# A change to a kernel

A Trainium2 kernel in Tile. Each change is traced through the code before it is run; then its result is given, and at the end why.

## The inputs

From the reference program:

~~~python
D_MODEL = 1024
BATCH = 1
SEQ = 1024
DEPTH = 2
N_MIXERS = 2
N_META = 16
POOL_WINDOWS = (2, 4, 8, 16)
N_POOL_GROUPS = len(POOL_WINDOWS)
POOL_GC = D_MODEL // N_POOL_GROUPS
HEAD_DIM = 64
N_HEADS = D_MODEL // (2 * HEAD_DIM)
V_DIM = 2 * HEAD_DIM
Q_BLOCK = 128
N_BUCKETS = 32
MAX_DISTANCE = 128
D_FF = ((8 * D_MODEL + 3 * 256 - 1) // (3 * 256)) * 256
N_POOL_LAYERS = (DEPTH + 1) // 2
N_ATTN_LAYERS = DEPTH // 2
RMS_EPS = 1e-6
NEG_INF = -1e30
kernel_name = "hybrid_pool_diffattn_swiglu"
_drawn_inputs = setup_inputs
def setup_inputs(seed: int = 0) -> dict:
    key = jax.random.key(seed)
    ks = jax.random.split(key, 20)
    f32 = jnp.float32
    nrm = lambda k, s, sc: jax.random.normal(k, s, f32) * sc
    D, F = D_MODEL, D_FF
    return {
        "x": nrm(ks[0], (BATCH, SEQ, D), 1.0),
        "meta_tokens": nrm(ks[1], (N_META, D), 1.0),
        "rel_bias": nrm(ks[2], (N_BUCKETS, N_HEADS), 0.5),
        "mix_norm_g": 1.0 + nrm(ks[3], (DEPTH, D), 0.05),
        "ffn_norm_g": 1.0 + nrm(ks[4], (DEPTH, D), 0.05),
        "pool_w": nrm(ks[5], (N_POOL_LAYERS, N_POOL_GROUPS, POOL_GC, POOL_GC), POOL_GC ** -0.5),
        "pool_scale": 1.0 + nrm(ks[6], (N_POOL_LAYERS, D), 0.1),
        "attn_w_qkv": nrm(ks[7], (N_ATTN_LAYERS, D, 3 * D), D ** -0.5),
        "attn_w_o": nrm(ks[8], (N_ATTN_LAYERS, D, D), D ** -0.5),
        "lambda_q1": nrm(ks[9], (N_ATTN_LAYERS, HEAD_DIM), 0.1),
        "lambda_k1": nrm(ks[10], (N_ATTN_LAYERS, HEAD_DIM), 0.1),
        "lambda_q2": nrm(ks[11], (N_ATTN_LAYERS, HEAD_DIM), 0.1),
        "lambda_k2": nrm(ks[12], (N_ATTN_LAYERS, HEAD_DIM), 0.1),
        "subln_g": 1.0 + nrm(ks[13], (N_ATTN_LAYERS, V_DIM), 0.05),
        "ffn_w_gate": nrm(ks[14], (DEPTH, D, F), D ** -0.5),
        "ffn_w_up": nrm(ks[15], (DEPTH, D, F), D ** -0.5),
        "ffn_w_down": nrm(ks[16], (DEPTH, F, D), F ** -0.5),
        "final_norm_g": 1.0 + nrm(ks[17], (D,), 0.05),
    }
def setup_inputs(seed=0):
    import zlib
    import numpy as np
    out = dict(_drawn_inputs(seed))
    spreads = {}
    factors = {}
    for name, (base, spread) in spreads.items():
        noise = np.random.default_rng([zlib.crc32(name.encode()), seed]).standard_normal(out[name].shape)
        drawn = base * np.exp(spread * noise) if base else spread * noise
        out[name] = __import__('jax').numpy.asarray(drawn.astype(out[name].dtype))
    for name, factor in factors.items():
        out[name] = (out[name] * factor).astype(out[name].dtype)
    return out
~~~

## The kernel

This version passes the check below. Parts that the changes do not touch are left out, as marked.

~~~python
import math
from contextlib import ExitStack, nullcontext
import numpy as np
import concourse.bass as bass
import concourse.tile as tile
from concourse import mybir
F32 = mybir.dt.float32
F32R = mybir.dt.float32r
AF = mybir.ActivationFunctionType
ALU = mybir.AluOpType
AX = mybir.AxisListType
P = 128
D = 1024
KT = D // P
N_META = 16
SEQ = 1024
L = SEQ + N_META
F = 2816
FT = F // P
NH = 8
HD = 64
WC = (348, 348, 344)
C0 = (0, 348, 696)
NCH = 3
WMAX = 348
XW = 384
HALO = 16
BANDW = P + HALO
# ... lines 29 to 35 stand in the diff
OUTS = ({0: 0, 2: 1, 4: 3, 6: 5, 7: 7}, PAIRS, PAIRS)
JOB = 6
NPRE = 3
EARLY = 4
HALF = 512
OFF1 = {1: 0, 2: 512, 0: 768}
W1 = {1: 512, 2: 256, 0: 256}
NT = 6
NRING = 5
PLAN = [1, 0, 1, 2, 1, 0, 2, 13]
PLANB = [4, 3, 2, 6, 0, 3, 2, 1]
PLAN6 = [1, 5, 1, 2, 1, 13, 1, 1]
PLAN6B = [3, 2, 0, 4, 0, 0, 3, 3]
PLAN7 = [3, 4, 1, 1, 0, 2, 10, 0]
PLAN7B = [8, 1, 4, 7, 0, 9, 1, 3]
KB = 116
NKB = 9
NBUCK = 32
# ... lines 54 to 59 left out
VCOLS = {"mix0": 0, "ffn0": 8, "mix1": 16, "ffn1": 24, "fin": 32, "pscale": 40, "subg": 48}
PACE = {1: (1, 0.75, 1, 1, 0.7), 2: (4, 1, 1, 1.5, 0.7)}
ORD = {getattr(mybir.EngineType, n) for n in ("PE","Activation","DVE","Pool",)}
def kblocks(n):
    return [(b, min(KB, L - b * KB)) for b in range(-(-n // KB))]
def drain(*gens):
    gens = list(gens)
    while gens:
        for g in list(gens):
            if next(g, gens) is gens:
                gens.remove(g)
def fill(gen, n):
    for _ in range(n):
        next(gen, None)
def weave(main, side):
    debt = 0.0
    for lead in side:
        debt += lead or 0.0
        while debt >= 1.0:
            next(main, None)
            debt -= 1.0
def seq(*gens):
    for g in gens:
        yield from g
class Trunk:
    def __init__(self, ctx, tc, ap):
        self.ctx, self.tc, self.nc, self.ap = ctx, tc, tc.nc, ap
        nc = self.nc
        self.const = ctx.enter_context(tc.tile_pool(name="const", bufs=1))
        self.xnp = ctx.enter_context(tc.tile_pool(name="xnp", bufs=6))
# ... lines 90 to 96 stand in the diff
        c = self.const
        self.ident = c.tile([P, P], F32, name="ident")
        self.ones = c.tile([P, P], F32, name="ones")
        self.vec = c.tile([P, 49], F32, name="vec")
        self.eps = c.tile([P, 1], F32, name="eps")
        self.flip = c.tile([P, P], F32, name="flip")
        nc.vector.memset(self.ones, 1.0)
        nc.vector.memset(self.eps, EPS)
        self.hs = None
        self.pre = {0: {"w": {}}}
    def gcol(self, nm, k):
        o = VCOLS[nm] + k
        return self.vec[:, o : o + 1]
    def psb(self, nm):
        return self.psB.tile([P, 512], F32, tag="b", name=nm)
    def psa(self, nm):
        return self.psA.tile([P, 2, 512], F32, tag="a", name=nm)
    def slot(self, i, dt, nm):
        return self.keep.tile([P, 3 * WMAX], dt, tag=f"d{i}", name=nm)
    def small(self, dt, nm):
        return self.keep.tile([P, WMAX], dt, tag="ah", bufs=7, name=nm)
    def fetch_w(self, src, pool, nm, tag, raw=None):
# ... lines 119 to 122 left out
    def split_w(self, raw, pool, nm, tag, eng=None, pieces=1):
# ... lines 124 to 128 left out
        else:
            wh = pool.tile([P, D], F32R, tag=f"{tag}h", name=f"{nm}_h")
            wl = pool.tile([P, D], F32R, tag=f"{tag}l", name=f"{nm}_l")
        nc.scalar.copy(wh, raw)
        step = D // pieces
        for o in range(0, D, step):
            sl = slice(o, o + step)
            eng.tensor_tensor(wl[:, sl], raw[:, sl], wh[:, sl].bitcast(F32), op=ALU.subtract)
        return wh, wl
    def load_w(self, src, pool, nm, tag, eng=None, pieces=1):
        return self.split_w(*self.fetch_w(src, pool, nm, tag), eng, pieces)
    def mm3(self, out, w, x, first, last, skip=False):
        nc = self.nc
        wh, wl = w
        xh, xl = x
        nc.tensor.matmul(out, wh, xh, start=first, stop=False, skip_group_check=skip)
        nc.tensor.matmul(out, wh, xl, start=False, stop=False, skip_group_check=skip)
        nc.tensor.matmul(out, wl, xh, start=False, stop=last, skip_group_check=skip)
# ... lines 147 to 153 stand in the diff
        late = []
        for k in range(KT):
            if ys:
                next(ys)
# ... lines 158 to 167 stand in the diff
                terms.append(sq)
            elif k:
                eng = nc.vector if (ys and k > LASTPOOL) or (w > WMAX and k % 2) else nc.gpsimd
                def add(eng=eng, acc=acc, x=(acc if n else prev), sq=sq):
                    eng.tensor_tensor(acc[:, :w], x[:, :w], sq[:, :w], op=ALU.add)
                if ys and eng is nc.vector:
                    late.append(add)
                else:
                    add()
                n = 1
            else:
                n = 0
            prev = sq
        for _ in range(lag):
            yield
        if ys:
# ... lines 184 to 190 stand in the diff
    def rstd_tail(self, out, terms, w, nm, wide=False, ps=None):
        nc = self.nc
        acc = terms[0]
        if wide:
            pair = self.psa(f"msr_{nm}")
# ... lines 196 to 209 stand in the diff
                src = st[:n, 2, c0:c1]
                nc.vector.tensor_reduce(src, ps[:n, : nt * ncol].rearrange("p (i j) -> p j i", j=ncol)[:, c0:c1, :], op=ALU.add, axis=AX.X)
            nc.scalar.activation(st[:n, 0, c0:c1], src, AF.Sqrt, bias=self.eps[:n], scale=1.0 / D)
            nc.vector.reciprocal(st[:n, 1, c0:c1], st[:n, 0, c0:c1])
        yield
# ... lines 215 to 220 stand in the diff
        out = {}
        drain(self.rstd_gen(out, h, a, b, nm, lag))
        return out[nm]
    def norm_gen(self, out, h, c, a, b, g, nm, lag=9, npool=3, acc=None, wide=False, ps=None):
        nc = self.nc
        w = b - a
        o = {}
        yield from self.rstd_gen(o, h, a, b, nm, lag, wide) if acc is None else self.rstd_tail(o, acc, w, nm, wide, ps)
        r = o[nm]
        yield
        xh = self.xnp.tile([P, KT, XW], F32R, tag="xx", name=f"xh_{nm}")
        xl = self.xnp.tile([P, KT, XW], F32R, tag="xx", name=f"xl_{nm}")
        for k in range(KT):
            t = self.tp.tile([P, WMAX], F32, tag="xt", bufs=3, name=f"xt_{nm}_{k}")
            nc.vector.scalar_tensor_tensor(t[:, :w], h[:, k, a:b], self.gcol(g, k), r[:, :w], op0=ALU.mult, op1=ALU.mult)
            nc.scalar.copy(xh[:, k, a:b], t[:, :w])
            eng = nc.gpsimd if (k % 2 == 1 and k // 2 < npool) else nc.vector
            eng.tensor_tensor(xl[:, k, a:b], t[:, :w], xh[:, k, a:b].bitcast(F32), op=ALU.subtract)
            yield
        out[c] = (xh, xl)
    def norm_split(self, h, c, a, b, g, nm, lag=9, npool=3):
        out = {}
        drain(self.norm_gen(out, h, c, a, b, g, nm, lag, npool))
        return out[c]
    def new_h(self, nm, cs=range(NCH)):
        pools = (self.keep, self.keep, self.hp2)
        return [pools[c].tile([P, KT, WMAX], F32, tag=f"h{c}", name=f"h{c}_{nm}") for c in cs]
    def open_ffn_pools(self, ctx):
        tc = self.tc
        self.fp = ctx.enter_context(tc.tile_pool(name="fp", bufs=7, reuse_waits="tile"))
        self.tp = ctx.enter_context(tc.tile_pool(name="tp", bufs=2, reuse_waits="tile"))
        self.hp2 = ctx.enter_context(tc.tile_pool(name="hp2", bufs=1, reuse_waits="tile"))
    def band_setup(self, mx, raw):
        nc = self.nc
        zero = self.tp.tile([P, WMAX], F32, tag="xt", bufs=3, name="zero")[:, :ZPAD]
# ... lines 256 to 263 left out
            g = slice(2 * j, 2 * j + 2)
            nc.vector.tensor_copy(body[:, g, :BANDW], raw[j][:, : 2 * BANDW].rearrange("p (g n) -> p g n", g=2))
        self.bt0 = []
        for g in range(4):
            d = raw[g // 2][:, 2 * BANDW + (g % 2) * HALO : 2 * BANDW + (g % 2) * HALO + HALO]
            nm = f"bt0_{g}"
            t = self.fp.tile([P, WMAX], F32R, tag="al", name=nm) if g % 2 else self.small(F32R, nm)
            nc.gpsimd.tensor_copy(t[:, HALO:256], body[:, g, HALO:256].bitcast(F32))
            nc.gpsimd.tensor_copy(t[:, :HALO], d)
            nc.gpsimd.tensor_tensor(self.bdl[:, g, :], d, t[:, :HALO].bitcast(F32), op=ALU.subtract)
            self.bt0.append(t)
    def tok_tile(self, c):
        n = WC[c] + (HALO if c else 0)
        return self.xnp.tile([P, 3, D], F32, tag="xx", name=f"tr_{c}"), [min(P, n - P * j) for j in range(3)]
    def tok_load(self, c, tok, order=(0, 1, 2)):
        nc, ap = self.nc, self.ap
        lead = HALO if c else 0
        xl, rows = tok
# ... lines 282 to 287 stand in the diff
        nc = self.nc
        xh = self.xnp.tile([P, 3, D], F32R, tag="xx", name=f"th_{c}")
        xl = self.xnp.tile([P, 3, D], F32R, tag="xx", name=f"tl_{c}")
        st = [self.tp.tile([P, 3], F32, tag="tst", bufs=6, name=f"tst_{c}_{j}") for j in range(3)]
        def stat(j):
            r = rows[j]
            nc.scalar.activation(xl[:r, j, :], raw[:r, j, :], AF.Square, accum_out=st[j][:r, 0:1])
            nc.scalar.activation(st[j][:r, 1:2], st[j][:r, 0:1], AF.Sqrt, bias=self.eps[:r], scale=1.0 / D)
            nc.vector.reciprocal(st[j][:r, 2:3], st[j][:r, 1:2])
        def hi(j, eng):
            r = rows[j]
            rs = st[j][:r, 2:3]
            src = raw[:r, j, :]
            if eng is nc.scalar:
                nc.scalar.activation(xh[:r, j, :], src, AF.Copy, scale=rs)
            else:
                eng.tensor_scalar(xh[:r, j, :], src, rs, None, op0=ALU.mult)
        def lo(j):
            r = rows[j]
            nc.vector.scalar_tensor_tensor(xl[:r, j, :], raw[:r, j, :], st[j][:r, 2:3], xh[:r, j, :].bitcast(F32), op0=ALU.mult, op1=ALU.subtract)
        return xh, xl, stat, hi, lo
    def pool_mm(self, c, ps, k, t, j, start, stop):
        xh, xl, rows = t
# ... lines 311 to 314 left out
        r = rows[j]
# ... lines 316 to 321 left out
        xh, xl, _ = t
        g, fs = k // 2, slice(k * P, k * P + P)
        self.nc.tensor.matmul(ps[:, :HALO], xh[:, 0, fs], self.bdl[:, g, :], start=False, stop=False)
    def pool_split(self, c, ps, ks, pp):
        nc = self.nc
        w = WC[c]
        for k in ks:
            ph = self.small(F32R, f"ph_{c}_{k}")
            nc.scalar.activation(ph[:, :w], ps[k][:, :w], AF.Copy, scale=self.gcol("mix0", k))
            pl = self.fp.tile([P, WMAX], F32R, tag="al", name=f"pl_{c}_{k}")
            pp[k] = ph[:, :w], pl[:, :w]
        for k in ks:
            ph, pl = pp[k]
            nc.vector.scalar_tensor_tensor(pl, ps[k][:, :w], self.gcol("mix0", k), ph.bitcast(F32), op0=ALU.mult, op1=ALU.subtract)
    def pool_out(self, c, m, pp, pw):
# ... lines 337 to 340 left out
        for kk in range(2):
            ww = [t[:, (m // 2) % 2, kk, (m % 2) * P : (m % 2) * P + P] for t in wv]
            self.mm3(ps[:, :w], ww, pp[kk], kk == 0, kk == 1)
        self.nc.vector.scalar_tensor_tensor(h[:, m, :w], ps[:, :w], self.gcol("pscale", m), h[:, m, :w], op0=ALU.mult, op1=ALU.add)
    def start(self, mx, tok, raw_band, pw, pre, nxt, load_rest):
        nc = self.nc
        w = WC[0]
        h = self.hs[0]
        rows = tok[1]
        xh, xl, stat, hi, lo = self.tok_tools(0, *tok)
        t = (xh, xl, rows)
        th1, tl1, stat1, hi1, lo1 = self.tok_tools(1, *nxt)
        self.band_setup(mx, raw_band)
        dm = self.psb("warm")
        for _ in range(NWARM):
            nc.tensor.matmul(dm[:, :P], self.ones, self.ones, start=True, stop=True)
        stat(1)
        hi(1, nc.vector)
# ... lines 359 to 366 stand in the diff
        done = {"gu": {}, "d": {}}
        def gate_up(f, i):
            done["gu"].setdefault(f, []).append(self.split_w(*pre["gu"][f][0][i], nc.gpsimd))
        ps = [self.psb(f"pl_0_{k}") for k in range(4)]
        for i in range(2):
            p2 = self.psa(f"pl_0_{4 + 2 * i}")
            ps += [p2[:, 0, :], p2[:, 1, :]]
        for j in (1, 0, 2):
            jobs = [list(self.pool_mm(0, ps[k], k, t, j, j == 1, j == 2)) for k in range(KT)]
            for i in range(2):
                for k in range(KT):
                    jobs[k][i]()
            if j == 0:
                for k in range(KT):
                    self.pool_edge(ps[k], k, t)
        acc = self.tp.tile([P, WMAX], F32, tag="acc", bufs=3, name="acc_f00")
        terms = [acc]
        pp, sqs = {}, {}
# ... lines 385 to 389 left out
        def square(g):
            for m in (2 * g, 2 * g + 1):
                sq = sqs[m] = self.tp.tile([P, WMAX], F32, tag="sq", bufs=4, name=f"sq_f00_{m}")
                nc.scalar.activation(sq[:, :w], h[:, m, :w], AF.Square)
                if m > NPRE:
                    if m % 2:
                        nc.vector.tensor_tensor(sq[:, :w], sqs[m - 1][:, :w], sq[:, :w], op=ALU.add)
                        terms.append(sq)
                elif m:
                    nc.gpsimd.tensor_tensor(acc[:, :w], (acc if m > 1 else sqs[0])[:, :w], sq[:, :w], op=ALU.add)
        def pl1(ks, j, start, stop):
            for k in ks:
                for mm in self.pool_mm(1, ps1[k], k, t1, j, start, stop):
# ... lines 403 to 406 left out
        def norm():
            ng.append(self.norm_gen(out, h, 0, 0, w, "ffn0", "f00", acc=terms, ps=ms[0]))
            next(ng[0])
        t1 = (th1, tl1, nxt[1])
# ... lines 411 to 415 left out
        steps = {
            "s0": lambda: split(0, 1), "s2": lambda: split(2, 3), "s4": lambda: split(4, 5), "s6": lambda: split(6, 7),
            "m0": lambda: mixed(0), "m1": lambda: mixed(1), "m2": lambda: mixed(2), "m3": lambda: mixed(3),
            "q0": lambda: square(0), "q1": lambda: square(1), "q2": lambda: square(2), "q3": lambda: square(3),
            "t0": lambda: stat1(0), "t1": lambda: stat1(1), "t2": lambda: stat1(2),
            "h0": lambda: hi1(0, V), "h1": lambda: hi1(1, V), "h2": lambda: hi1(2, V),
            "l0": lambda: lo1(0), "l1": lambda: lo1(1), "l2": lambda: lo1(2),
            "g00": lambda: gate_up(0, 0), "g01": lambda: gate_up(0, 1), "g10": lambda: gate_up(1, 0), "g11": lambda: gate_up(1, 1),
            "o": open_banks, "p1": lambda: pl1(ps1, 1, True, False), "p0": lambda: pl1(ps1, 0, False, False), "p2": lambda: pl1(ps1, 2, False, True),
            "a0": lambda: sums(0), "a1": lambda: sums(1), "a2": lambda: sums(2),
            "n": norm, "r": lambda: next(ng[0]), "x": load_rest,
        }
        for nm in START.split():
            steps[nm]()
        ng = ng[0]
        drain(ng)
# ... lines 432 to 434 left out
        return pw, out[0], t1, ps1
    def mix_gen(self, c, tok, pw, terms, lead, rate, given):
        nc = self.nc
        acc = terms[0]
# ... lines 439 to 452 left out
        def square(g):
            for m in (2 * g, 2 * g + 1):
                sq = self.tp.tile([P, WMAX], F32, tag="sq", bufs=4, name=f"sq_f0{c}_{m}")
                nc.scalar.activation(sq[:, :w], h[:, m, :w], AF.Square)
                if m > 5:
                    terms.append(sq)
                elif m:
                    nc.gpsimd.tensor_tensor(acc[:, :w], (acc if m > 1 else pp["sq"])[:, :w], sq[:, :w], op=ALU.add)
                pp["sq"] = sq
# ... lines 462 to 473 left out
    def ffn(self, l, xn, rng, done, head=None, hook=None, tailhook=None, nf=2, pre=None, begin=None, cs=range(NCH)):
# ... lines 475 to 477 left out
        def phase_a(f, c, g, u, by_k=False):
# ... lines 479 to 488 left out
            st = self.tp.tile([P, WMAX], F32, tag="silu", bufs=3, name=f"s_{l}_{f}_{c}")
            nc.scalar.activation(st[:, :w], ps[:, 0, :w], AF.Silu)
            at = st
            nc.vector.tensor_tensor(at[:, :w], ps[:, 1, :w], st[:, :w], op=ALU.mult)
            ah = self.small(F32R, f"ah_{l}_{f}_{c}")
            al = self.fp.tile([P, WMAX], F32R, tag="al", name=f"al_{l}_{f}_{c}")
# ... lines 495 to 515 left out
        for j, fs in enumerate(chunks):
# ... lines 517 to 522 left out
            if first:
# ... lines 524 to 528 left out
                if True:
                    for n, c in enumerate(cs):
                        main = seq(*[phase_a(f, c, *ws[f], True) for f in fs], phase_b(j, fs, c))
                        if head and n + 1 < NCH:
                            weave(main, head(n + 1))
                        drain(main)
                if hook:
                    hook()
            elif j == 1:
                self.nd = 0
                tw = self.twist0(xn)
                run = seq(*[phase_a(f, c, *ws[f]) for c in (1, 0, 2) for f in fs])
                while not next(tw):
                    fill(run, 3)
                while not next(tw):
                    fill(run, 2)
                drain(run)
            elif last:
                drain(self.down0(j - 1, acts), tw)
                for f in fs:
                    load_d(f)
                aa = [seq(*[phase_a(f, c, *ws[f]) for f in fs]) for c in cs]
                drain(seq(aa[0], aa[1], phase_b(j, fs, cs[0])))
                drain(seq(phase_b(j, fs, cs[1], range(HOLD)), aa[2], phase_b(j, fs, cs[1], range(HOLD, KT))), done(cs[0]))
                tailhook(1)
                drain(phase_b(j, fs, cs[2]), done(cs[1]))
                tailhook(0)
                drain(done(cs[2]))
                tailhook(2)
            else:
                sg = {}
                drain(self.gate0(j, xn, sg))
                drain(self.down0(j - 1, acts))
                drain(self.up0(j, xn, sg, acts))
# ... lines 563 to 568 left out
    def unit0(self, src, nm):
        t = self.ring0(nm)
        hi, lo = t[:, :HALF], t[:, HALF:]
# ... lines 572 to 577 left out
    def t0(self, nm):
        tags = ("silu", "sq", "acc", "xt", "sq", "silu", "acc", "xt", "sq", "silu", "acc", "xt", "sq")
        self.nt0 = getattr(self, "nt0", -1) + 1
        tag = tags[self.nt0 % len(tags)]
        return self.tp.tile([P, WMAX], F32, tag=tag, bufs=4 if tag == "sq" else 3, name=nm)
    def twist0(self, xn):
        V = self.nc.vector
        rows = [self.slot(i, F32R, f"tw_{i}") for i in range(8)]
        def row(i):
            return rows[i // 3][:, i % 3 * WMAX : i % 3 * WMAX + WMAX]
        T = self.T0 = {(n, hl, k): row((n - 1) * 8 + hl * 4 + k) for n in (1, 2, 3) for hl in range(2) for k in range(4)}
        for k in range(4):
            for hl in range(2):
                T[4, hl, k] = xn[1][hl][:, k, :WMAX]
        def part(j, i, k):
            return [xn[j][hl][:, 4 * i + k, :WMAX].bitcast(F32) for hl in range(2)]
        def pair(n, k):
            return [T[n, hl, k] for hl in range(2)]
        def diff(nm, a, b, op=ALU.subtract):
            d, e = self.t0(f"{nm}d"), self.t0(f"{nm}e")
# ... lines 598 to 601 left out
        def more(nm, a, b, op):
            d = self.t0(f"{nm}d")
# ... lines 604 to 606 left out
        for k in range(4):
# ... lines 608 to 611 left out
            t2 = more(f"u2_{k}", b11, t3, ALU.add)
            self.split(t2, *pair(2, k))
            yield
            t1 = diff(f"u1_{k}", b12, b11)
            self.split(t1, *pair(1, k))
# ... lines 617 to 627 left out
    def wino0(self, p, nm, src, xn, use):
        nc, ap = self.nc, self.ap
        V, G = nc.vector, nc.gpsimd
        held = {}
        def hold(i, j, b):
            t = held[i, j] = self.t0(f"c{nm}0_{p}_{i}{j}")
# ... lines 634 to 639 left out
        A = {(i + 1, k + 1): raw[i][:, k * HALF : k * HALF + HALF] for i in range(2) for k in range(2)}
        w2 = WC[2]
        xw = self.psa(f"xw_{nm}0_{p}")
        X, W = (xw[:, i, :WMAX] for i in range(2))
# ... lines 644 to 663 left out
        Y = bank("y0")[:, :WMAX]
# ... lines 665 to 681 left out
        Z = bank("z0")[:, :WMAX]
# ... lines 683 to 689 left out
    def gate0(self, p, xn, s):
        def use(i, j, t):
            if j == 2:
                d = self.t0(f"s2_{p}_{i}")[:, : WC[2]]
# ... lines 694 to 697 left out
        yield from self.wino0(p, "g", "gate", xn, use)
    def up0(self, p, xn, s, acts):
        nc = self.nc
        def use(i, j, t):
            d = s.pop((i, j)) if j == 2 else t
            nc.vector.tensor_tensor(d, t, d if j == 2 else s.pop((i, j)), op=ALU.mult)
            ah = self.small(F32R, f"ah0_{p}_{i}_{j}")[:, : WC[j]]
            al = self.fp.tile([P, WMAX], F32R, tag="al", name=f"al0_{p}_{i}_{j}")[:, : WC[j]]
            self.split(d, ah, al)
            acts[2 * p + i, j] = (ah, al)
        yield from self.wino0(p, "u", "up", xn, use)
    def down0(self, p, acts):
# ... lines 710 to 712 left out
        for q in range(2):
            u = [self.unit0(raw[i][:, q * HALF : q * HALF + HALF], f"d0_{p}_{q}{i}") for i in range(2)]
# ... lines 715 to 724 left out
    def setup_bias(self):
# ... lines 726 to 730 left out
        with tc.tile_pool(name="su", bufs=1) as su:
# ... lines 732 to 744 left out
            pr = su.tile([P, 2, HD], F32, name="pr")
            nc.vector.tensor_tensor(pr[:, 0, :], lv[:, 0, :], lv[:, 1, :], op=ALU.mult)
            nc.vector.tensor_tensor(pr[:, 1, :], lv[:, 2, :], lv[:, 3, :], op=ALU.mult)
            sm = su.tile([P, 2], F32, name="sm")
            nc.vector.tensor_reduce(sm, pr, op=ALU.add, axis=AX.X)
# ... lines 750 to 752 left out
            nc.vector.tensor_scalar(self.subg, self.gcol("subg", 0), 1.0 - LAMBDA_INIT, None, op0=ALU.mult)
# ... lines 754 to 762 left out
    def attn_prep(self, h):
        s = self.pre.pop(h, {"w": {}})
        pl = self.ap_pool
        def new(i, n):
            nm = f"qk{i}_{h}"
            t = pl.tile([P, L], F32R, tag=f"qk{i}", name=nm) if h % 2 else self.slot(i, F32R, nm)
            return t[:, :n]
        for m in range(2):
            s["qs", m] = new(m, SEQ)
            s["kd", m] = new(2 + m, L)
        s["kl"] = new(6, L)
        c = 1 - h % 2
        v = self.keep.tile([P, KT, WMAX], F32R, tag=f"h{c}", name=f"vhl_{h}").rearrange("p k n -> p (k n)")
        s["vhl"] = v[:KB, : NKB * 2 * P].rearrange("p (b n) -> p b n", n=2 * P)
# ... lines 777 to 780 left out
    def proj_step(self, h, s, xn, step):
# ... lines 782 to 797 left out
        if wi == 0:
            o -= N_META
            sc = HD ** -0.5
            for m in range(2):
# ... lines 802 to 804 left out
                nc.vector.scalar_tensor_tensor(q[oth, o : o + w], ps[own, :w], sc, q[own, o : o + w].bitcast(F32), op0=ALU.mult, op1=ALU.subtract)
# ... lines 806 to 820 left out
    def v_split(self, h, s, c):
# ... lines 822 to 824 left out
        for i, (kb, rows) in enumerate(kblocks(L)[3 * c : 3 * c + 3]):
            nc.tensor.transpose(pt[:rows, i, :], vt[:, i * KB : i * KB + rows], self.ident)
        full = 3 if c < 2 else 2
        parts = [(0, full, KB)] + ([(2, 3, L - 8 * KB)] if c == 2 else [])
        for i0, i1, rows in parts:
            vh = s["vhl"][:rows, 3 * c + i0 : 3 * c + i1, 0:P]
            vl = s["vhl"][:rows, 3 * c + i0 : 3 * c + i1, P : 2 * P]
            nc.scalar.copy(vh, pt[:rows, i0:i1, :])
            nc.vector.tensor_tensor(vl, pt[:rows, i0:i1, :], vh.bitcast(F32), op=ALU.subtract)
# ... lines 834 to 843 left out
    def scores(self, h, s, i):
# ... lines 845 to 863 left out
        def score(out, m, ka, kb, low):
            if low:
                nc.tensor.matmul(out, qz[m], s["kl"][:, ka:kb], start=False, stop=True)
            else:
                nc.tensor.matmul(out, s["qs", m][:, qsl], s["kd", m][:, ka:kb], start=True, stop=False)
# ... lines 869 to 881 left out
        if nseg == 1:
            tail = t[:, :, w - bw : w]
            nc.vector.tensor_tensor(tail, tail, bias.unsqueeze(1).to_broadcast([P, 2, bw]), op=ALU.add)
            nc.vector.tensor_reduce(negm, t[:, :, :w], op=ALU.max, axis=AX.X, negate=True)
        for m in (1, 0):
            nm = negm[:, m : m + 1]
            if nseg == 2:
                tail = main[m][:, nseg - 1, w - bw : w]
                nc.vector.tensor_tensor(tail, tail, bias, op=ALU.add)
# ... lines 891 to 900 left out
            if k0:
                s2 = self.sp.tile([P, 1], F32, tag="s2", bufs=2, name=f"s2_{h}_{m}")
                nc.scalar.activation(e[:, :k0], ovf[m], AF.Exp, bias=nm, accum_out=s2)
                nc.vector.tensor_tensor(sm, sm, s2, op=ALU.add)
            nc.vector.reciprocal(rs[:, m : m + 1], sm)
            if m:
                nc.vector.tensor_tensor(rs[:, 1:2], rs[:, 1:2], self.lam, op=ALU.mult)
                nc.gpsimd.tensor_scalar(e[:, :n], e[:, :n], rs[:, 1:2], 1.0, op0=ALU.mult, op1=ALU.mult)
            E[m] = e
        nc.vector.scalar_tensor_tensor(E[0][:, :n], E[0][:, :n], rs[:, 0:1], E[1][:, :n], op0=ALU.mult, op1=ALU.subtract)
        nb = -(-n // KB)
        end = min(nb * KB, L)
# ... lines 913 to 915 left out
    def flip_a(self, h, i, a):
# ... lines 917 to 919 left out
        ah = self.ap_pool.tile([KB, NKB, P], F32R, tag="ath", bufs=1, name=f"ath_{h}_{i}")
        al = self.ap_pool.tile([KB, NKB, P], F32R, tag="atl", bufs=1, name=f"atl_{h}_{i}")
        for b0 in range(0, len(bl), 4):
            grp = bl[b0 : b0 + 4]
            pt = self.psb(f"at_{h}_{i}_{b0}").rearrange("p (b n) -> p b n", n=P)
            for j, (kb, rows) in enumerate(grp):
                nc.tensor.transpose(pt[:rows, j, :], a[:, kb * KB : kb * KB + rows], self.ident)
            rows = grp[0][1]
            assert all(r == rows for _, r in grp)
            hv = ah[:rows, b0 : b0 + len(grp), :]
            nc.scalar.copy(hv, pt[:rows, : len(grp), :])
            nc.vector.tensor_tensor(al[:rows, b0 : b0 + len(grp), :], pt[:rows, : len(grp), :], hv.bitcast(F32), op=ALU.subtract)
        return ah, al
    def attend(self, h, s, i, aa, o8, ssq):
# ... lines 934 to 938 left out
        def full(j):
            kb, rows = bl[j]
            nc.tensor.matmul(po[:, : 2 * P], ah[:rows, kb, :], s["vhl"][:rows, kb, :], start=j == 0, stop=j == nl)
        for j in range(nl):
            full(j)
        for kb, rows in bl:
            nc.tensor.matmul(po[:, :P], al[:rows, kb, :], s["vhl"][:rows, kb, :P], start=False, stop=False)
# ... lines 946 to 950 left out
    def finish_head(self, h, o8, ssq):
# ... lines 952 to 956 left out
        nc.gpsimd.tensor_tensor(o8, o8, r8.unsqueeze(2).to_broadcast([P, 8, P]), op=ALU.mult)
        return o8
    def store_head(self, h, o8, ox, rng):
        nc = self.nc
        for j in range(2):
# ... lines 962 to 970 left out
            for p0, p1, hv, lv in pieces:
                src = pt[:, p0 - lo : p1 - lo]
                nc.scalar.activation(hv, src, AF.Copy, scale=self.subg)
                nc.vector.scalar_tensor_tensor(lv, src, self.subg, hv.bitcast(F32), op0=ALU.mult, op1=ALU.subtract)
# ... lines 975 to 982 left out
    def part8(self, t, hl, k):
        o = k * HALF if k < 6 else (2 * hl + k - 6) * HALF
        return (t[0][hl] if k < 6 else t[1][0])[:, o : o + HALF]
    def load_ox(self, j, t, h0, h1):
        lo = HALF * j
        for hl in range(2):
            for a, b in ((h0, min(h1, 6)), (max(h0, 6), h1)):
                if a < b:
                    src = self.odram[a:b, hl, :, lo : lo + HALF].rearrange("h p n -> p h n")
                    o = a * HALF if a < 6 else (2 * hl + a - 6) * HALF
                    dst = t[0][hl] if a < 6 else t[1][0]
                    self.nc.sync.dma_start(dst[:, o : o + (b - a) * HALF].rearrange("p (h n) -> p h n", n=HALF).bitcast(F32), src)
    def wo_early_gen(self, oxs, ws):
        nc = self.nc
        q = HALF // 2
# ... lines 998 to 1015 left out
    def attention(self, xn, rng):
        tc = self.tc
        self.odram = tc.dram_tile((NH, 2, P, SEQ), F32, name="odram")
        with tc.tile_pool(name="att", bufs=1, reuse_waits="tile") as apool, tc.tile_pool(name="att_s", bufs=4, reuse_waits="tile") as sp:
# ... lines 1020 to 1035 left out
            for h in range(NH):
                nxt = None
                if h + 1 < NH:
# ... lines 1039 to 1042 left out
                    plan = PLAN
                    after = PLANB
                    if h == NH - 2:
# ... lines 1046 to 1048 left out
                        plan, after = PLAN6, PLAN6B
                    filler = self.proj_gen(h + 1, nxt, xn, order)
                    if h == NH - 2:
                        filler = seq(filler, self.wo_early_gen(ox, ws))
                else:
                    plan, after = PLAN7, PLAN7B
                o8 = apool.tile([P, 8, P], F32, tag="o8", bufs=2, name=f"o8_{h}")
                ssq = sp.tile([P, 8], F32, tag="ssq", bufs=2, name=f"ssq_{h}")
                for i in range(8):
                    n = plan[i]
# ... lines 1059 to 1134 left out
    def tt(self, nm, dt=F32):
        return self.tmp.tile([P, HALF], dt, tag="t", name=nm)
    def norm_half(self, j, g, nm, out):
# ... lines 1138 to 1140 left out
        for k in range(KT):
            sq = self.tt(f"sq_{nm}_{k}")
            nc.scalar.activation(sq, h[:, k, :], AF.Square)
            if k % 4 == 0:
                accs.append(sq)
            else:
                eng = nc.vector if k > 3 else nc.gpsimd
                eng.tensor_tensor(accs[-1], accs[-1], sq, op=ALU.add)
# ... lines 1149 to 1157 left out
        pr = self.psb(f"mr_{nm}")
        for i in range(4):
            nc.tensor.matmul(pr[:, i * P : i * P + P], st[:, 1, i : i + 1].to_broadcast([P, P]), self.ident, start=True, stop=True)
        r = self.tt(f"r_{nm}")
        nc.scalar.copy(r, pr)
# ... lines 1163 to 1166 left out
        for k in range(KT):
            t = self.tt(f"xt_{nm}_{k}")
            nc.vector.scalar_tensor_tensor(t, h[:, k, :], self.gcol(g, k), r, op0=ALU.mult, op1=ALU.mult)
# ... lines 1170 to 1174 left out
    def split(self, src, hi, lo, eng=None):
        self.nc.scalar.copy(hi, src)
        (eng or self.nc.vector).tensor_tensor(lo, src, hi.bitcast(F32), op=ALU.subtract)
    def unit(self, src, nm, pool=None, tag="u", eng=None, f2=False):
        t = (pool or self.ring).tile([P, 2, HALF], F32R, tag=tag, name=nm)
        hi, lo = t[:, 0, :], t[:, 1, :]
# ... lines 1181 to 1190 left out
    def twist_gen(self, x):
# ... lines 1192 to 1195 left out
        def diff(nm, a, b, op=ALU.subtract, eng=V):
# ... lines 1197 to 1206 left out
        tq = {(n, hl): self.tq.tile([P, 4, HALF], F32R, tag=f"T{n}{hl}", name=f"T{n}{hl}") for n, hl in ((3, 1), (2, 0), (2, 1), (1, 0), (1, 1))}
        self.T = {}
        for k in range(4):
# ... lines 1210 to 1212 left out
            o = (4 + k % 2) * HALF
            self.T[3, 0, k] = x[k // 2][1][0][:, o : o + HALF]
        def pair(n, k):
            return [self.T[n, hl, k] for hl in range(2)]
        for k in range(4):
# ... lines 1218 to 1221 left out
            t2 = more(f"t2_{k}", b11, t3)
            self.split(t2, *pair(2, k))
            yield
            t1 = diff(f"t1_{k}", b12, b11)
            self.split(t1, *pair(1, k))
# ... lines 1227 to 1236 left out
    def acts1(self, ps, f, lo, w, s, ah, al):
# ... lines 1238 to 1240 left out
        nc.vector.tensor_tensor(st[:, :w], ps[:, 1, :w], st[:, :w], op=ALU.mult)
        self.split(st[:, :w], ah[:, s, lo : lo + w], al[:, s, lo : lo + w])
    def plain_up(self, f, x, lo, w, gu, s, a):
        j, o = divmod(lo, HALF)
# ... lines 1245 to 1252 left out
    def gu_units(self, f, nm, late=None):
        ap = self.ap
        raw = self.raw2([ap["gate"][FT + f], ap["up"][FT + f]], f"raw_{nm}")
        return [[self.unit(raw[:, g, i * HALF : i * HALF + HALF], f"{nm}_{g}{i}", *((late, f"e{g}{i}") if late and g + i else ())) for i in range(2)] for g in range(2)]
    def wino(self, p, nm, src, x, use):
        nc, ap = self.nc, self.ap
        V, G = nc.vector, nc.gpsimd
        held = {}
        def hold(i, j, b):
            if nm == "u" and i == j == 1:
                t = self.actp.tile([P, HALF], F32, tag="ex", name=f"c{nm}_{p}_{i}{j}")
# ... lines 1264 to 1272 left out
        A = {(i + 1, k + 1): raw[:, i, k * HALF : k * HALF + HALF] for i in range(2) for k in range(2)}
# ... lines 1274 to 1315 left out
    def new_a(self, p):
        return [self.actp.tile([P, 2, 2 * HALF], F32R, tag=f"a{i}", name=f"a{i}_{p}") for i in "hl"]
    def gate_gen(self, p, x, s):
# ... lines 1319 to 1321 left out
        yield from self.wino(p, "g", "gate", x, use)
    def up_gen(self, p, x, s, a):
        def use(i, j, t):
            self.nc.vector.tensor_tensor(t, t, s.pop((i, j)), op=ALU.mult)
            self.split(t, *(v[:, i, j * HALF : j * HALF + HALF] for v in a))
        yield from self.wino(p, "u", "up", x, use)
# ... lines 1328 to 1338 left out
    def down_gen(self, p, a):
        raw = self.down_raw(p)
        for q in range(4):
            u = self.down_unit(p, raw, q)
            for e in range(2):
                m = 2 * q + e
                for lo in (0, HALF):
                    ps = self.psb(f"yd_{p}_{m}_{lo}")
                    self.down_mm(ps, u, e, a, lo, HALF, (0, 1), True, True)
                    self.down_add(m, lo, HALF, ps)
                yield
    def down_chunk(self, p, us, a, lo, w):
        for m in range(KT):
            ps = self.psb(f"yd_{p}_{m}_{lo}")[:, :w]
            self.down_mm(ps, us[m // 2], m % 2, a, lo, w, (0, 1), True, True)
            self.down_add(m, lo, w, ps)
            yield
    def down_last(self, p, us, a, lo, w):
        ps = [self.psa(f"yd_{p}_0_{lo}")[:, 0, :w]] + [self.psb(f"yd_{p}_{m}_{lo}")[:, :w] for m in range(1, 5)]
        for m in range(5):
            self.down_mm(ps[m], us[m // 2], m % 2, a, lo, w, (0,), True, False)
        yield a[0][:, 1, lo:]
        for m in range(KT):
            if m > 4:
                ps.append(self.psb(f"yd_{p}_{m}_{lo}")[:, :w])
                self.down_mm(ps[m], us[m // 2], m % 2, a, lo, w, (0,), True, False)
            self.down_mm(ps[m], us[m // 2], m % 2, a, lo, w, (1,), False, True)
            self.down_add(m, lo, w, ps[m])
            yield
    def final_rstd(self, c, ro, ys=None, extra=None):
        nc = self.nc
        w, o = W1[c], OFF1[c]
        h = self.H[:, :, o : o + w]
        for _ in self.rstd_gen(ro, h, 0, w, f"fin{c}", FINLAG[c], c == 1, ys, extra):
            if ys:
                for k in (1, 4, 6):
                    nc.scalar.activation(h[:, k, :], h[:, k, :], AF.Copy, scale=self.gcol("fin", k))
            yield
    def final_out(self, c, ro, pk=()):
        nc, ap = self.nc, self.ap
# ... lines 1379 to 1390 stand in the diff
            yield
    def layer1(self, ox, ws, part):
        nc, tc, ap = self.nc, self.tc, self.ap
        NP = FT // 2
        with ExitStack() as right, ExitStack() as left:
            with tc.using_default_side("right"):
                hp = right.enter_context(tc.tile_pool(name="hp", bufs=1, reuse_waits="tile"))
                self.tmp = right.enter_context(tc.tile_pool(name="tmp", bufs=NT, reuse_waits="tile"))
            self.H = H = hp.tile([P, KT, 2 * HALF], F32, name="H")
            self.hh = [H[:, :, j * HALF : j * HALF + HALF] for j in range(2)]
            for j in range(2):
                nc.sync.dma_start(self.hh[j], self.hdram[:, :, N_META + j * HALF : N_META + j * HALF + HALF])
            x = {}
            wr = []
            for i in range(2):
                t = self.keep.tile([P, KT, WMAX], F32R, tag=f"h{i}", name=f"wor_{i}").rearrange("p k n -> p (k n)")
                raw = self.wp.tile([P, D], F32, tag="raw", bufs=2, name=f"raw_wor_{i}")
                nc.sync.dma_start(raw, ap["wo2"][i])
# ... lines 1409 to 1412 left out
            drain(self.wo_last(ox[0], wr))
            n0 = self.norm_half(0, "ffn1", "f10", x)
            drain(self.wo_gen(list(range(4, KT)) + list(range(4)), ox[1], ws, part), n0)
# ... lines 1416 to 1419 left out
            self.z = [self.actp.tile([P, HALF], F32, tag=f"z{i}", name=f"z{i}") for i in range(4)]
# ... lines 1421 to 1423 left out
            def plain(j, f):
                if f not in gu:
                    gu[f] = self.gu_units(f, f"c{f}{j}")
                yield from self.plain_up(f, x, j * HALF, HALF, gu[f], f % 2, a)
            def paced(gen, side, step):
                for n, _ in enumerate(gen):
                    if n % step == step - 1 and side:
                        if next(side[0], True):
                            side.clear()
            drain(seq(plain(0, 0), plain(0, 1)), n1)
# ... lines 1434 to 1436 left out
            tw = self.twist_gen(x)
            paced(seq(plain(1, 1), plain(1, 0)), [tw], 4)
            paced(self.down_gen(0, a), [tw], 2)
            a = self.new_a(1)
            one = [tw]
            paced(seq(plain(1, 2), plain(1, 3)), one, 4)
            while one and not next(tw):
                pass
            del gu[2]
            paced(seq(plain(0, 3), plain(0, 2)), [tw], 3)
            for p in range(2, NP - 1):
                s = {}
                drain(self.gate_gen(p, x, s))
                drain(self.down_gen(p - 1, a))
                a = self.new_a(p)
                drain(self.up_gen(p, x, s, a))
            p = NP - 1
            drain(tw)
# ... lines 1455 to 1461 stand in the diff
            down = self.down_gen(p - 1, prev)
            drain(aa(0, 1))
            drain(down)
            drain(aa(0, 2))
            drain(aa(0, 0))
            gu[1] = self.gu_units(2 * p + 1, "e1", late)
            raw = self.down_raw(p)
            us = [self.down_unit(p, raw, q, late, f"d{q}") for q in range(4)]
            drain(aa(1, 1))
            drain(self.down_chunk(p, us, a, OFF1[1], W1[1]))
            ro = {}
            drain(seq(aa(1, 2), self.down_chunk(p, us, a, OFF1[2], W1[2])), self.final_rstd(1, ro))
# ... lines 1474 to 1484 stand in the diff
    def run(self):
        nc, tc, ap = self.nc, self.tc, self.ap
        full = [(0, w) for w in WC]
        tail = [(N_META, WC[0]), (0, WC[1]), (0, WC[2])]
        self.hdram = hdram = tc.dram_tile((P, KT, L), F32, name="hdram")
        with ExitStack() as fctx:
            self.open_ffn_pools(fctx)
            self.hs = self.new_h("0", (0,))
            def load_x(c):
                src = ap["x"][:, KT * C0[c] : KT * (C0[c] + WC[c])].rearrange("p (k n) -> p k n", k=KT)
                for k0 in (0, 4):
                    nc.sync.dma_start(self.hs[c][:, k0 : k0 + 4, : WC[c]], src[:, k0 : k0 + 4, :])
            warm = self.warm = self.const.tile([P, 1], F32, name="warm")
            nc.scalar.activation(warm, self.eps, AF.Sqrt)
            mctx = ExitStack()
            mx = mctx.enter_context(tc.tile_pool(name="mx", bufs=1, reuse_waits="tile"))
            nc.sync.dma_start(self.vec, ap["vecs"])
            tok = {0: self.tok_tile(0)}
            self.tok_load(0, tok[0], (1,))
            raw_band = []
            for j in range(2):
                t = self.tp.tile([P, WMAX], F32, tag="silu", bufs=3, name=f"raw_band{j}")
# ... lines 1507 to 1541 left out
            def head(c):
                w = WC[c]
                acc = self.tp.tile([P, WMAX], F32, tag="acc", bufs=3, name=f"acc_f0{c}")
                terms = [acc]
# ... lines 1546 to 1558 left out
                for n, _ in enumerate(self.norm_gen(xn0, self.hs[c], c, 0, w, "ffn0", f"f0{c}", acc=terms)):
# ... lines 1560 to 1563 left out
            def done(c):
                yield from self.norm_gen(xn1, self.hs[c], c, 0, WC[c], "mix1", f"m1{c}", wide=c > 0)
# ... lines 1566 to 1569 left out
        ox, ws, part = self.attention(xn1, tail)
# ... lines 1571 to 1606 left out
def kernel(**inputs):
    import concourse.bacc as _bacc
    from concourse.bass_utils import run_bass_kernel_spmd as _run
# ... lines 1610 to 1614 left out
    xt = xtok.T.reshape(KT, P, L).transpose(1, 0, 2)
# ... lines 1616 to 1648 left out
~~~

## The check

Each version is built for the chip and then run in the instruction-level simulator with its race detector on. The run must end, and the outputs must be finite and agree with the reference within bounds. A version can fail by a data race, a semaphore race, a deadlock, NaN or inf, wrong values, a read of memory that it has not written, or a refusal by the build. The simulator fills memory that was never written with NaN and refuses most reads of bytes that still belong to an earlier tile. Tile gives a tile its slot at its first write; tiles of one tag take their slots in the order in which the code first writes them, while other ready work may be reordered; a deadlock over slots is found when the kernel is built. The race detector takes semaphore waits and drains, with what follows from them, as order. Queue order serves between TensorE's matmuls and transposes, except in the row-tile case below; on another engine it does not order a compute instruction's write after an earlier compute instruction's read, whatever the distance. It also counts as data races, when nothing orders them, two engines on one PSUM bank and 32-partition quadrant, reads included; two matmuls from different row tiles of one tiling mode into one bank and quadrant; and two Pool instructions in which different Q7 cores both read or both write the same 16 partitions, the cores being counted from each operand's start partition. A wait on an engine's compute instruction covers its earlier compute instructions. Most reads of SBUF or PSUM bytes last written under another tensor's name are refused, padding included.

## Change 1, to the kernel above

~~~diff
--- before.py
+++ after.py
@@ -29,7 +29,7 @@
 ZPAD = 164
 NWARM = 12
 HOLD = 5
-START = "s0 s2 m0 s4 t1 m1 h1 g00 q0 s6 l1 t0 q1 g01 m2 h0 m3 o p1 a0 q2 q3 a1 a2 l0 p0 t2 n g10 g11 x h2 r l2 p2"
+START = "s0 s2 m0 s4 t1 m1 h1 g00 q0 s6 l1 t0 q1 g01 m2 m3 o p1 a0 q2 q3 h0 a1 a2 l0 p0 t2 n g10 g11 x h2 r l2 p2"
 FINLAG = (0, 14, 7)
 LASTPOOL = 3
 PAIRS = {1: 0, 3: 2, 5: 4, 7: 6}
@@ -90,7 +90,7 @@
         self.wk = ctx.enter_context(ExitStack())
         self.wp = self.wk.enter_context(tc.tile_pool(name="wp", bufs=4))
         self.keep = self.wk.enter_context(tc.tile_pool(name="keep", bufs=1))
-        self.tw = WMAX
+        self.tw, self.nacc, self.nsq = WMAX, 3, 4
         self.nd = 0
         self.psA = ctx.enter_context(tc.tile_pool(name="psA", bufs=2, space=bass.MemoryType.PSUM))
         self.psB = ctx.enter_context(tc.tile_pool(name="psB", bufs=4, space=bass.MemoryType.PSUM))
@@ -147,7 +147,7 @@
     def rstd_gen(self, out, h, a, b, nm, lag=9, wide=False, ys=None, extra=None):
         nc = self.nc
         w = b - a
-        acc = self.tp.tile([P, self.tw], F32, tag="acc", bufs=3, name=f"acc_{nm}")
+        acc = self.tp.tile([P, self.tw], F32, tag="acc", bufs=self.nacc, name=f"acc_{nm}")
         terms = [acc]
         if ys:
             nc.scalar.activation(self.warm, next(ys)[:, 0:1].bitcast(F32), AF.Sqrt, bias=self.eps, scale=0.0)
@@ -158,10 +158,10 @@
                 next(extra)
                 if late:
                     late.pop()()
-            sq = self.tp.tile([P, self.tw], F32, tag="sq", bufs=4, name=f"sq_{nm}_{k}")
+            sq = self.tp.tile([P, self.tw], F32, tag="sq", bufs=self.nsq, name=f"sq_{nm}_{k}")
             nc.scalar.activation(sq[:, :w], h[:, k, a:b], AF.Square)
             if ys and k == LASTPOOL + 1:
-                acc = self.tp.tile([P, self.tw], F32, tag="acc", bufs=3, name=f"acc2_{nm}")
+                acc = self.tp.tile([P, self.tw], F32, tag="acc", bufs=self.nacc, name=f"acc2_{nm}")
                 terms.append(acc)
                 n = 0
             elif ys and k == KT - 1:
@@ -184,7 +184,8 @@
             drain(extra)
         yield from self.rstd_tail(out, terms, w, nm, wide)
     def stat_mm(self, ps, t, w, i):
-        blk = [(j, min(KB, w - j)) for j in range(0, w, KB)]
+        kb = KB if w % P else P
+        blk = [(j, min(kb, w - j)) for j in range(0, w, kb)]
         for j, (o, n) in enumerate(blk):
             c = i * len(blk) + j
             self.nc.tensor.matmul(ps[:n, c : c + 1], t[:, o : o + n], self.ones[:, 0:1], start=True, stop=True)
@@ -196,14 +197,15 @@
         given = ps is not None
         if not given:
             ps = pair[:, 0, :] if wide else self.psb(f"ms_{nm}")
-        blk = [(j, min(KB, w - j)) for j in range(0, w, KB)]
+        kb = KB if w % P else P
+        blk = [(j, min(kb, w - j)) for j in range(0, w, kb)]
         ncol, nt = len(blk), len(terms)
         rows = min(n for _, n in blk)
         st = self.tp.tile([P, 3, 5], F32, tag="st", bufs=2, name=f"st_{nm}")
         for i, t in enumerate(terms):
             if not given:
                 self.stat_mm(ps, t, w, i)
-        parts = [(0, ncol, KB)] if rows == KB else [(0, ncol - 1, KB), (ncol - 1, ncol, rows)]
+        parts = [(0, ncol, kb)] if rows == kb else [(0, ncol - 1, kb), (ncol - 1, ncol, rows)]
         for c0, c1, n in parts:
             src = ps[:n, c0:c1]
             if nt > 1:
@@ -215,6 +217,8 @@
         pr = pair[:, 1, :] if wide else self.psb(f"mr_{nm}")
         for j, (o, n) in enumerate(blk):
             nc.tensor.matmul(pr[:, o : o + n], st[:n, 1, j : j + 1].to_broadcast([n, P]), self.ident[:n, :n], start=True, stop=True)
+        if nm == "fin0":
+            out[nm, "p"] = pr
         nc.scalar.copy(acc[:, :w], pr[:, :w])
         out[nm] = acc
     def rstd(self, h, a, b, nm, lag=0):
@@ -282,6 +286,7 @@
         for j in order:
             r = rows[j]
             t0 = C0[c] - lead + P * j
+            r = min(-(-r // 16) * 16, L - t0)
             nc.sync.dma_start(xl[:r, j, :], ap["xtok"][t0 : t0 + r])
         return xl, rows
     def tok_tools(self, c, raw, rows):
@@ -359,8 +364,8 @@
         lo(1)
         stat(0)
         hi(0, nc.vector)
+        lo(0)
         stat(2)
-        lo(0)
         hi(2, nc.scalar)
         lo(2)
         pw = [self.split_w(*x, nc.gpsimd) for x in pw]
@@ -1379,12 +1384,13 @@
         w, o = W1[c], OFF1[c]
         h = self.H[:, :, o : o + w]
         r = ro[f"fin{c}"]
+        rv = ro.get((f"fin{c}", "p"), r)
         for k in range(KT):
             hk = h[:, k, :]
             if k in pk:
                 nc.gpsimd.tensor_tensor(hk, hk, r[:, :w], op=ALU.mult)
             else:
-                nc.vector.scalar_tensor_tensor(hk, hk, self.gcol("fin", k), r[:, :w], op0=ALU.mult, op1=ALU.mult)
+                nc.vector.scalar_tensor_tensor(hk, hk, self.gcol("fin", k), rv[:, :w], op0=ALU.mult, op1=ALU.mult)
             if k in OUTS[c]:
                 k0 = OUTS[c][k]
                 nc.sync.dma_start(ap["out"].rearrange("(k p) n -> p k n", p=P)[:, k0 : k + 1, o : o + w], h[:, k0 : k + 1, :])
@@ -1455,7 +1461,7 @@
             tqx.close()
             late = left.enter_context(tc.tile_pool(name="late", bufs=1, reuse_waits="tile"))
             self.tp = left.enter_context(tc.tile_pool(name="tpl", bufs=2, reuse_waits="tile"))
-            self.tw = HALF
+            self.tw, self.nacc, self.nsq = HALF, 4, 3
             prev, a = a, self.new_a(p)
             gu = [self.gu_units(2 * p, "e0"), None]
             aa = lambda s, c: self.plain_up(2 * p + s, x, OFF1[c], W1[c], gu[s], s, a)
@@ -1474,11 +1480,22 @@
             o1 = self.final_out(1, ro)
             tail = self.final_rstd(2, ro)
             for n, _ in enumerate(aa(1, 0)):
-                next(tail, None)
+                if n < 6:
+                    next(tail)
                 if n % 2:
                     next(o1)
-            drain(tail)
-            extra = seq(o1, self.final_out(2, ro))
+            o2 = self.final_out(2, ro)
+            def plan():
+                next(tail)
+                next(tail)
+                yield
+                next(o1)
+                yield
+                next(tail, None)
+                yield
+                yield from o1
+                yield from o2
+            extra = plan()
             with tc.manual_schedule(engines=ORD):
                 drain(self.final_rstd(0, ro, self.down_last(p, us, a, OFF1[0], W1[0]), extra))
                 drain(self.final_out(0, ro, (1, 4, 6)))
~~~

### Trace

**Step 1. The hunks in order.**
- `START`: `h0` moves from between `m2` and `m3` to after `q3`.
- `self.nacc, self.nsq = 3, 4`, later `4, 3`: buffer counts of tags `acc` and `sq`.
- `rstd_gen`: both `acc` tiles and `sq` use those counts.
- `stat_mm` and `rstd_tail`: block size 128 instead of 116 when `w` is a multiple of 128.
- `rstd_tail`: for `fin0`, `pr` (PSUM) is also published in `out`.
- `tok_load`: row count rounded up to 16, capped at `L - t0`.
- `start`: `lo(0)` now precedes `stat(2)`.
- `final_out`: the VectorE branch reads `rv`, which is PSUM for `fin0`.
- `layer1`: at most six `next(tail)` in the `aa(1, 0)` loop; the rest of `tail` moves into `plan()`, which becomes `extra` inside `tc.manual_schedule(engines=ORD)`.

**Step 2. START.** `hi1(0, V)` needs `t0`, which comes earlier. It writes `xh[:, 0]` of chunk 1. Its readers in the string are `l0` and `p0`, both still later, and `p1` uses j=1. The body of `open_banks` is left out, but the printed name `p1` works on block 1. The moved write still precedes its printed readers.

**Step 3. start().** `lo(0)` reads `raw`, `st[0]` and `xh[:, 0]`, written by `stat(0)` and `hi(0)`, both before it. `stat(2)` touches block 2 and `st[2]`. They are independent.

**Step 4. tok_load.** Chunk 0: 348 rows give 128, 128, 92; the last becomes 96 at t0 = 256. Chunk 1: 364 gives 128, 128, 108, the last 112 at t0 = 348 - 16 + 256 = 588. Chunk 2: 344 + 16 = 360, last 104, rounded to 112, t0 = 680 + 256 = 936, cap 1040 - 936 = 104. No read passes the 1040 tokens, and the 128-row tile holds 112. The returned `rows` stays unrounded, so compute ignores the extra rows.

**Step 5. Block size.** w = 512: kb = 128, four blocks, `rows` = 128, `parts = [(0, 4, 128)]`. w = 256: two blocks. w = 348: 348 % 128 = 92, so kb = 116 and three blocks. w = 344: kb = 116, last 112. `st` has five columns, enough. `self.ident[:n, :n]` with n = 128 fits `[P, P]`. With two or three terms at w = 256 there are at most six PSUM columns, each written before its reduce.

**Step 6. acc and sq slots.** Live `acc` tiles at the end are `fin1`, `fin2`, `fin0` and `acc2_fin0`: four, with four slots. For `sq` with three slots in `fin0`: sq4 and sq5 are read by the late add that runs at k = 6, before sq6 is created. The late add for sq6 runs at k = 7. sq7 takes the slot of sq4, whose last reader is already written. One `acc` tile more and one `sq` tile fewer of equal size leave the space unchanged.

**Step 7. rv.** In `final_out(0)`, `scalar_tensor_tensor` takes `hk` from SBUF, the gain as a pointer scalar, and `rv` from PSUM. That is one PSUM tensor input, inside the limit of one that the Trainium skill's PSUM page sets. The `pk` branch on GpSimd still reads `r` in SBUF, filled by `nc.scalar.copy`. The bytes of `pr` are written by the broadcast matmuls over all 256 columns.

**Step 8. Counting `tail`.** `final_rstd(2, ro)` calls `rstd_gen` with lag `FINLAG[2]` = 7 and `wide` = `c == 1` = False. The k loop yields nothing, so calls 1 to 7 stop at the lag yields. Call 8 enters `rstd_tail`, does the statistics and stops at its `yield`. Call 9 makes `mr_fin2`, copies it and ends. That `rstd_tail` has only one yield agrees with `fin0`, where each yield would apply the gain to k = 1, 4, 6 once.

The body of `plain_up` is partly left out, so its yield count is not visible. With at least six yields, the loop makes calls 1 to 6. `plan()` then makes 7 and 8, and `next(tail, None)` makes 9. `ro["fin2"]` is set before `o2` starts, since its body is lazy. `next(o1)` in `plan()` would fail only if the loop had used up all eight yields of `o1`; the deciding lines are not printed.

**Step 9. Which PSUM tiles does call 8 need, and when?** As `wide` is False and `ps` is None, the line is `ps = pair[:, 0, :] if wide else self.psb(f"ms_{nm}")`. So `ms_fin2` takes a slot of tag `b`. `psB` has `bufs=4`; `psA` has two slots of two banks, so all eight banks are taken.

In the old code `drain(tail)` ran before `down_last` began. Now `fin0` goes first:
- `next(ys)` in the `warm` activation runs `down_last` to its first yield. It creates one `psa` tile for m = 0 and `self.psb(...)` for m = 1, 2, 3, 4. Each is written by `down_mm(..., (0,), True, False)`. All four `b` slots are now held.
- k = 0: `next(ys)` runs m = 0: the second half of `ps[0]` and `down_add(0)`. That releases only the `psa` tile.
- k = 0: `next(extra)` runs the first segment of `plan()`: call 7, then call 8, so `ms_fin2` is made and `stat_mm` writes it.

**Step 10. Can `ms_fin2` get a slot?** The tiles for m = 1 to 4 each still await `self.down_mm(ps[m], ..., (1,), False, True)` and `self.down_add`. For m = 1 these are written at the `next(ys)` of k = 1, after call 8. So the first write of `ms_fin2` on PE waits for a release of `ps[1]`, or of 2, 3 or 4. Every such release waits for a matmul that stands later in PE order.

Could the scheduler move the m = 1 matmuls ahead? The code sits in `with tc.manual_schedule(engines=ORD)`, and `ORD` contains `PE`. The name and its engine list indicate that PE keeps the written order there, so PE would wait on itself.

**Step 11. Does another count avoid it?** If `plain_up` yields more than six times, the guard `n < 6` still stops at call 6. With fewer yields, call 8 comes later or never, and `ro["fin2"]` would be absent. A larger `psB` made in unseen lines would need banks taken from `psA`; nothing printed does that. Old `extra` (`o1`, then `final_out(2)`) made no PSUM tile, so the five accumulators of `down_last` fitted exactly.

**Step 12. Weighing.** The token rows, block size, `sq` rotation and PSUM operand all close. The fault is the fifth `b` tile, `ms_fin2`, demanded between m = 0 and m = 1 of `down_last` while four accumulators hold all four slots. Under the ordered PE schedule it occurs every time, and it would be found as a slot deadlock when the kernel is built, before any race or value is checked. The remaining doubt is whether unseen lines replace `psB`, or whether the scheduler still has freedom on PE. The forecast is a deadlock.

Verdict before the run: it deadlocks (chance of passing: 10 in 100).

### Result

The version deadlocked.

~~~text
DeadlockException: Deadlock detected!
Tile ms_fin2_19814 (needed by I-19816, InstMatmult from kernel.py::191) is waiting for a slot of tag 'b' of pool 'psB' (bufs=4); all of that tag's slots are held by yd_10_1_768_19790, yd_10_2_768_19791, yd_10_3_768_19792, yd_10_4_768_19793.
If the tiles on a line above must be live at the same time, raise bufs= for their tag or give some of them another tag.
  line 1662, in kernel: with tile.TileContext(nc, schedule_with_timeline_sim=True) as tc, ExitStack() as ctx:
~~~

## Trying a fix

Steps 9 and 10 found it: `ms_fin2` wants a fifth `b` slot of `psB` (`bufs=4`) while `yd_10_1_768` to `yd_10_4_768` hold all four. The statistics must follow the m = 1 matmuls and `down_add`, so the first two segments of `plan()` change places.

~~~diff
--- before.py
+++ after.py
@@ -1487,8 +1487,8 @@
             o2 = self.final_out(2, ro)
             def plan():
+                next(o1)
+                yield
                 next(tail)
                 next(tail)
-                yield
-                next(o1)
                 yield
                 next(tail, None)
~~~

`ms_fin2` is now first written at k = 1, after the m = 1 matmuls and `down_add`, so an earlier reader can free its slot. `mr_fin2` follows m = 2. The yields of `plan()` and the calls on `tail` and `o1` keep their number. The left-out body of `down_add` is a risk if it holds its PSUM tile longer, and the deadlock may have hidden a later race. A pass is likely. Chance of passing: 80 in 100.

The patched version passed the check.

The run confirms that the patched order builds and passes the check; it was not run on a chip. The patch cures the slot cycle and keeps the statistics inside `down_last`, moving calls 7 and 8 from right after m = 0 to right after m = 1. "The statistics must follow the m = 1 matmuls" is too strong: they could also precede `down_last`. The forecast named the left-out body of `down_add` as a risk.

## Why change 1 failed

The deciding rule comes from the check's description and the message: a tile gets its slot at its first write, and with no slot free that write waits for a release. A release that stands later in an engine order that is held fixed cannot come. Before the change, `drain(tail)` stood ahead of `down_last`, so both PSUM tiles of `tail` were written before the accumulators took the slots.

On a chip. The build stops while the instructions are being ordered, so no program exists and nothing reaches a chip.

The trace in hindsight. The forecast of a deadlock was right, and by the real cause; steps 9 and 10 decided it.

Step 2 rested partly on the left-out `open_banks`, step 8 on the yield count of `plain_up`, and step 10 on reading the meaning of `manual_schedule` from its name. The result settles that `psB` still has four slots there and that PE had no way round. It does not print the yield count, but all four accumulators still hold their slots, which puts call 8 before m = 1 and so takes at least six yields. The pass of the patched version, which keeps the remaining edits, supports the closings of steps 2 to 7 as far as this check goes.

To carry over. When code that makes tiles of a tag is moved into the middle of code that keeps tiles of that tag live, count the slots of the tag at every interleaving point. Where none is free, check that a release can come before the waiting write: it cannot if it depends on that write or stands later in an engine order that is held fixed.
